# A change to a kernel

A Trainium2 kernel in Tile. Each change is traced through the code before it is run; then its result is given, and at the end why.

## The inputs

From the reference program:

~~~python
D_MODEL = 1024
BATCH = 1
SEQ = 512
DEPTH = 2
GRID_W = 64
CTX_LEN = 256
BLOCK_Q = 128
ROPE_THETA = 10000.0
EPS = 1e-6
NEG_INF = -1e30
N_BRANCH = 4
BRANCH_W = D_MODEL // N_BRANCH
HEAD_DIM = 64
A_HEADS = BRANCH_W // HEAD_DIM
A_Q_RANK = D_MODEL // 4
A_KV_RANK = D_MODEL // 8
A_NOPE = 64
A_ROPE = 32
A_V = BRANCH_W // A_HEADS
B_HEADS = BRANCH_W // HEAD_DIM
B_KV_HEADS = 2
WINDOW = 128
C_HEADS = BRANCH_W // HEAD_DIM
NA_KH = 8
NA_KW = 16
NA_QROWS = BLOCK_Q // GRID_W
D_HEADS = BRANCH_W // HEAD_DIM
D_KV_HEADS = 2
A_COLS = A_Q_RANK + A_KV_RANK + A_ROPE
B_COLS = (B_HEADS + 2 * B_KV_HEADS) * HEAD_DIM
C_COLS = 3 * C_HEADS * HEAD_DIM
D_COLS = (D_HEADS + 2 * D_KV_HEADS) * HEAD_DIM
IN_COLS = A_COLS + B_COLS + C_COLS + D_COLS
N_GROUPS = 4
EXPERTS_PER_GROUP = 8
N_EXPERTS = N_GROUPS * EXPERTS_PER_GROUP
TOP_K_IN_GROUP = 2
EXPERT_FF = D_MODEL // 4
MOE_BLOCK = 128
kernel_name = 'hybrid_gated_mixers_hier_moe_dit'
_drawn_inputs = setup_inputs
def setup_inputs(seed: int = 0) -> dict:
    key = jax.random.key(seed)
    keys = iter(jax.random.split(key, 40))
    L, D = DEPTH, D_MODEL
    def normal(shape, std=1.0):
        return std * jax.random.normal(next(keys), shape, jnp.float32)
    def dense(shape, fan_in, gain=1.0):
        return normal(shape, gain * fan_in ** -0.5)
    def norm_gain(shape):
        return 1.0 + normal(shape, 0.01)
    return {
        'x': normal((BATCH, SEQ, D)),
        'c': normal((BATCH, D)),
        'ctx': normal((BATCH, CTX_LEN, D)),
        'c_ctx': normal((D,)),
        'w_mod': dense((L, D, 6 * D), D, 0.5),
        'b_mod': normal((L, 6 * D), 0.01),
        'g_norm_mix': norm_gain((L, D)),
        'w_in': dense((L, D, IN_COLS), D),
        'g_q_a': norm_gain((L, A_Q_RANK)),
        'w_q_b': dense((L, A_Q_RANK, A_HEADS * (A_NOPE + A_ROPE)), A_Q_RANK),
        'g_kv_a': norm_gain((L, A_KV_RANK)),
        'w_kv_b': dense((L, A_KV_RANK, A_HEADS * (A_NOPE + A_V)), A_KV_RANK),
        'sink_b': normal((L, B_HEADS), 0.5),
        'rpb_c': normal((L, C_HEADS, 2 * NA_KH - 1, 2 * NA_KW - 1), 0.1),
        'g_q_d': norm_gain((L, HEAD_DIM)),
        'g_k_d': norm_gain((L, HEAD_DIM)),
        'w_gate': dense((L, N_BRANCH, D, D), D),
        'b_gate': normal((L, N_BRANCH, D), 0.01),
        'w_branch': dense((L, N_BRANCH, BRANCH_W, D), BRANCH_W),
        'w_out': dense((L, D, D), D),
        'g_norm_ffn': norm_gain((L, D)),
        'w_group': dense((L, D, N_GROUPS), D),
        'b_group': normal((L, N_GROUPS), 0.01),
        'w_router': dense((L, D, N_EXPERTS), D),
        'b_router': normal((L, N_EXPERTS), 0.01),
        'w_ff1': dense((L, N_EXPERTS, D, EXPERT_FF), D),
        'w_ff3': dense((L, N_EXPERTS, D, EXPERT_FF), D),
        'w_ff2': dense((L, N_EXPERTS, EXPERT_FF, D), EXPERT_FF),
        'g_final': norm_gain((D,)),
    }
def setup_inputs(seed=0):
    import zlib
    import numpy as np
    out = dict(_drawn_inputs(seed))
    spreads = {}
    factors = {'b_mod': 3.255,
     'g_norm_mix': 8.0,
     'g_q_a': 8.0,
     'g_kv_a': 8.0,
     'sink_b': 8.0,
     'rpb_c': 8.0,
     'g_q_d': 8.0,
     'g_k_d': 8.0,
     'b_gate': 8.0,
     'g_norm_ffn': 3.826,
     'b_group': 4.387,
     'b_router': 5.921,
     'g_final': 5.482}
    for name, (base, spread) in spreads.items():
        noise = np.random.default_rng([zlib.crc32(name.encode()), seed]).standard_normal(out[name].shape)
        drawn = base * np.exp(spread * noise) if base else spread * noise
        out[name] = jnp.asarray(drawn.astype(out[name].dtype))
    for name, factor in factors.items():
        out[name] = (out[name] * factor).astype(out[name].dtype)
    return out
~~~

## The kernel

This version passes the check below. Parts that the changes do not touch are left out, as marked.

~~~python
import math
from contextlib import ExitStack, nullcontext
import numpy as np
import concourse.bass as bass
import concourse.tile as tile
from concourse import mybir
F32 = mybir.dt.float32
F32R = mybir.dt.float32r
BF = mybir.dt.bfloat16
I32 = mybir.dt.int32
AF = mybir.ActivationFunctionType
ALU = mybir.AluOpType
# ... lines 13 to 15 left out
D = 1024
# ... lines 17 to 125 left out
        self.gen, self.deps, self.lat, self.slots, self.need = gen, deps, lat, slots, need
        self.on, self.done, self.t, self.ready = False, False, 0.0, 0.0
# ... lines 128 to 150 left out
        it.on = True
# ... lines 152 to 157 left out
        for cls, after in self.used:
# ... lines 159 to 204 left out
class Build:
# ... lines 206 to 208 left out
    def slot(self, dt=F32, name="slot"):
        if self.fl:
            self.fl.free -= 1
        return self.slots.tile([128, SLOT], dt, name=name, tag="slot", bufs=NSLOT)
# ... lines 213 to 227 left out
    def gslot(self, dt=F32, name="gslot"):
        return self.slots.tile([128, SLOT], dt, name=name, tag="gslot", bufs=NGSLOT)
# ... lines 230 to 233 left out
    def split(self, H, L, src, scale=None, eng=None):
        nc = self.nc
        if scale is None:
            nc.scalar.activation(H, src, AF.Copy)
            (eng or nc.vector).tensor_tensor(L, src, H.bitcast(F32), op=ALU.subtract)
        else:
            nc.scalar.activation(H, src, AF.Copy, scale=scale)
            nc.vector.scalar_tensor_tensor(L, src, scale, H.bitcast(F32), op0=ALU.mult, op1=ALU.subtract)
# ... lines 242 to 268 left out
    def rstd(self, ss, n, mul=None, add=None):
        o = self.tiny.tile([128, 8], F32, name="rs", tag="rs", bufs=6)
        if add is None:
            self.nc.vector.tensor_scalar(o[:, :n], ss, 1.0 if mul is None else mul, EPS, op0=ALU.mult, op1=ALU.add)
        else:
            self.nc.vector.tensor_scalar(o[:, :n], ss, add, EPS, op0=ALU.add, op1=ALU.add)
# ... lines 275 to 277 left out
    def run(self):
        tc, nc = self.tc, self.nc
        with ExitStack() as es:
            E = es.enter_context
            self.cst = E(tc.tile_pool(name="cst", bufs=1))
            self.tiny = E(tc.tile_pool(name="tiny", bufs=1))
            self.ps = E(tc.tile_pool(name="ps", bufs=1, space=PSUM))
            self.dram = E(tc.tile_pool(name="dram", bufs=1, space=DRAM))
            self.slots = E(tc.tile_pool(name="slots", bufs=1))
# ... lines 287 to 294 left out
    def setup(self):
# ... lines 296 to 304 left out
        self.oneb = c.tile([128, 128], BF, name="oneb")
        nc.vector.memset(self.oneb, 1.0)
        def rest():
# ... lines 308 to 311 left out
            self.trib = c.tile([128, 128], BF, name="trib")
        self.rest = rest
    def silu_c(self):
        nc = self.nc
        th = self.tiny.tile([128, 8, 2], F32, name="th0")
        nc.scalar.activation(th, self.cc, AF.Tanh, scale=0.5)
# ... lines 318 to 334 left out
    def mod_seg(self, l, q, new, use=None):
        nc = self.nc
        sl = self.gslot(name="mrow")
# ... lines 338 to 359 left out
    def mix_rows(self, l):
        nc = self.nc
        g = self.gslot(name="gmix")
        sh, A = ([self.slot(name="mixrow") for _ in range(2)] for _ in range(2))
        nc.sync.dma_start(g, bcast(self.a["g_mix"][l]))
        for r in range(2):
            nc.sync.dma_start(sh[r], bcast(self.modd[l][r, 0:D]))
            nc.sync.dma_start(A[r], bcast(self.modd[l][r, D:2 * D]))
            nc.vector.scalar_tensor_tensor(A[r], A[r], 1.0, g, op0=ALU.add, op1=ALU.mult)
        return sh, A
    def begin(self):
# ... lines 371 to 382 left out
        for t in range(6):
            junk = self.gslot(name="junk")
            ss = self.tiny.tile([128, 1], F32, name="ss", tag="ss", bufs=6)
            nc.scalar.activation(junk, x[t], AF.Square, scale=1.0 / 32.0, accum_out=ss)
            rs = self.rstd(ss, 1)
            nc.vector.tensor_scalar(x[t], x[t], rs[:, 0:1], None, op0=ALU.mult)
            tp = self.sps()
            for k in range(8):
                self.tr(tp[:, k * 128:(k + 1) * 128], x[t][:, k * 128:(k + 1) * 128])
            dst, n, t0 = (self.xT[0], 2, t * 128) if t < 4 else (self.xT[1], 4, t * 128 - 512)
            tp = tp.rearrange("p (k n) -> p k n", k=8)
            for i, d in enumerate(dst):
                if i % 2:
                    nc.vector.tensor_copy(d[:, :, t0:t0 + 128], tp[:, i * n:(i + 1) * n])
                else:
                    nc.scalar.activation(d[:, :, t0:t0 + 128], tp[:, i * n:(i + 1) * n], AF.Copy)
        parts = []
        for raw in raws:
            parts.append((self.slot(F32R, "wH"), self.slot(F32R, "wL")))
            self.split(*parts[-1], raw)
        self.unit2 = lambda hl, k: parts[k // 4][hl][:, (k % 4) * 256:(k % 4 + 1) * 256]
        self.mixc = [self.cst.tile([128, 8, 2], F32, name="mixc%d" % q) for q in range(2)]
        def columns(q, row):
            ps = self.bank()
            for c in range(2):
                self.tr(ps[:, c * 128:(c + 1) * 128], row[:, c * 128:(c + 1) * 128])
            v = ps[:, :256].rearrange("p (c g z) -> p g c z", c=2, g=4)[:, :, :, 0:2]
            out = self.mixc[q].rearrange("p (g c) r -> p g c r", c=2)
            g = gcol.rearrange("p (g c) -> p g c", c=2)
            for c in range(2):
                if q == 0:
                    nc.vector.tensor_copy(out[:, :, c], v[:, :, c])
                else:
                    nc.vector.scalar_tensor_tensor(out[:, :, c], v[:, :, c], 1.0, g[:, :, c, None].to_broadcast([128, 4, 2]),
                                                   op0=ALU.add, op1=ALU.mult)
        for q in (1, 0):
            for _ in self.mod_seg(0, q, self.slot, lambda row: columns(q, row)):
                pass
    def layer(self, l, x):
        tc, nc = self.tc, self.nc
        self.l, self.wc, self.LT = l, l == 0, LT[l]
        self.nt = 6 if self.wc else 4
        with ExitStack() as es:
            self.sm, self.nt1 = es.enter_context(tc.tile_pool(name=f"sm{l}", bufs=1, reuse_waits="tile")), NT1
            if l == 0:
                with tc.manual_schedule(engines={mybir.EngineType.SP, mybir.EngineType.PE}):
                    self.begin()
                    self.rest()
                self.mix = None, None
            with tc.manual_schedule(engines={mybir.EngineType.PE}):
                self.dense(x, *self.mix)
            if self.stop <= 10 * l + 3:
                return
        with ExitStack() as es:
            self.sm, self.nt1 = es.enter_context(tc.tile_pool(name=f"sn{l}", bufs=1, reuse_waits="tile")), 4
            with tc.manual_schedule(engines={mybir.EngineType.PE}):
                self.out_proj()
# ... lines 440 to 450 stand in the diff
        ss = self.tiny.tile([128, 1], F32, name="ss", tag="ss", bufs=6)
        nc.scalar.activation(out, x, AF.Square, scale=1.0 / 32.0, accum_out=ss)
        rs = self.rstd(ss, 1)
        nc.vector.scalar_tensor_tensor(out, x, rs[:, 0:1], gain, op0=ALU.mult, op1=ALU.mult)
        return rs
    def dense(self, x, sh, A):
        f = self.fl = Flow(NSLOT - 14 if self.l else NSLOT - 10, FILL[self.l])
        if self.l == 0:
            norms = self.norm0()
        else:
            norms = self.norm1(x, sh, A)
            self.filler(norms[:NG])
        f.norms = norms
        self.attention(norms)
        self.merge()
        E = mybir.EngineType
        with self.tc.manual_schedule(engines={E.DVE, E.Activation, E.Pool}):
            f.run(norms)
            if not f.fill.on:
                f.step(f.fill)
        f.run()
        self.fl = None
    def h_tiles(self):
        self.hlat = [[self.slot(F32R, "hT").rearrange("p (k n) -> p k n", k=2) for _ in range(4)] for _ in range(2)]
        self.hctx = [[self.slot(F32R, "hT").rearrange("p (k n) -> p k n", k=4) for _ in range(2)] for _ in range(2)]
    def norm0(self):
        nc, f = self.nc, self.fl
        self.h_tiles()
        sh, A = self.mixc
        def pair(k, r):
            n = (2, 4)[r]
            tiles = []
            for i in (k, k + 1):
                src = self.xT[r][i // n][:, i % n]
                H, L = ((self.hlat, self.hctx)[r][z][i // n][:, i % n] for z in range(2))
                a, b = A[:, i, r:r + 1], sh[:, i, r:r + 1]
                if i == k:
                    nc.vector.tensor_scalar(src, src, a, b, op0=ALU.mult, op1=ALU.add)
                    nc.scalar.activation(H, src, AF.Copy)
                else:
                    nc.scalar.activation(src, src, AF.Identity, scale=a, bias=b)
                    nc.scalar.activation(H, src, AF.Copy)
                tiles.append((L, src, H))
            def low():
                for L, src, H in tiles:
                    nc.vector.tensor_tensor(L, src, H.bitcast(F32), op=ALU.subtract)
                self.give((k + 1) % n == n - 1)
            return low
        def chain(r):
            last = None
            for k in range(0, 8, 2):
                low = pair(k, r)
                if last:
                    last()
                last = low
            last()
        def until(t):
            yield t, ()
        E = mybir.EngineType
        with self.tc.manual_schedule(engines={E.DVE, E.Activation, E.Pool}):
            chain(0)
            self.filler([])
            f.step(f.fill)
            chain(1)
        items = [f.item(until(t)) for t in (9500.0, 15500.0)]
        f.items += items
        f.fill.deps = items[:1]
        return items[:1] * 4 + items[1:] * 2
    def filler(self, deps):
        self.fl.fill = Item(self.gates(), deps, 0.0, 0, ())
    def norm1(self, x, sh, A):
        nc, l, f = self.nc, self.l, self.fl
        self.h_tiles()
        def row(t):
            if t >= 6:
# ... lines 526 to 536 stand in the diff
                for i in range(NAHEAD):
                    row(i)
            yield self.LT["row"] + self.LT["rows"] * t, ("S",)
            tp = self.sps()
            f.use("S", self.LT["norm"])
            for k in range(8):
                self.tr(tp[:, k * 128:(k + 1) * 128], self.h[t][:, k * 128:(k + 1) * 128])
            h, n, t0 = (self.hlat, 2, t * 128) if t < 4 else (self.hctx, 4, t * 128 - 512)
            tp = tp.rearrange("p (k n) -> p k n", k=8)
            part = [(h[0][i][:, :, t0:t0 + 128], h[1][i][:, :, t0:t0 + 128], tp[:, i * n:(i + 1) * n]) for i in range(8 // n)]
            for H, L, src in part:
                nc.scalar.activation(H, src, AF.Copy)
            row(t + NAHEAD)
            for H, L, src in part:
                nc.vector.tensor_tensor(L, src, H.bitcast(F32), op=ALU.subtract)
            self.give(1 + 2 * (t == 3 or t == 5 and l > 0))
            yield self.LT["norm"], ()
        f.items += [f.item(tile(t), need=()) for t in range(6)]
        return list(f.items)
    def hsl(self, hl, k, t0, n):
        if t0 < 512:
            return self.hlat[hl][k // 2][:, k % 2, t0:t0 + n]
        return self.hctx[hl][k // 4][:, k % 4, t0 - 512:t0 - 512 + n]
    def in_unit(self, u):
        eng = self.nc.gpsimd if u in UPOOL else None
        return self.unit(self.a["w_in"][self.l, u - 2].rearrange("p k n -> p (k n)"), 8, None, eng)
    def proj(self, W, t, n=256):
        ps = self.bank()
        self.mm3(ps[:, :n], [(self.hsl(0, k, t * 128, 128), self.hsl(1, k, t * 128, 128), W(0, k), W(1, k))
                               for k in range(8)])
        return ps
    def projT(self, W, c0, t0, n):
        ps = self.bank()
        c = slice(c0, c0 + 128)
        out = ps[:, :n]
        seen = lambda z, k: self.hsl(z, k, t0, n)
        if t0 == 0:
            seen = lambda z, k: self.hsl(z, k, t0, n).rearrange("p (r b c) -> p r b c", r=8, c=8)
            out = out.rearrange("p (b r c) -> p r b c", r=8, c=8)
        self.mm3(out, [(W(0, k)[:, c], W(1, k)[:, c], seen(0, k), seen(1, k)) for k in range(8)])
        return ps
    def nop(self, give=0, fn=None):
        self.give(give)
        if fn:
            fn()
        return
        yield
    def t1(self, name):
        return self.sm.tile([128, 256], F32, name=name, tag="t1", bufs=self.nt1)
    def rope(self, dst, src, C, S, h, rot):
        nc = self.nc
        n = h * rot
        t1, t2 = self.t1("r1"), self.t1("r2")
        v = lambda ap: ap.rearrange("p (h d) -> p h d", h=h)
        w = lambda ap: ap.rearrange("p h (r z c) -> p h r z c", r=2, z=2)
        nc.vector.tensor_tensor(v(t1[:, :n]), src, C, op=ALU.mult)
        for z in range(2):
            nc.vector.tensor_tensor(w(v(t2[:, :n]))[:, :, :, z], w(src)[:, :, :, 1 - z], w(S)[:, :, :, z], op=ALU.mult)
        nc.vector.tensor_tensor(dst, v(t1[:, :n]), v(t2[:, :n]), op=ALU.add)
    def transposed(self, srcs):
        tp = self.bank()
        for i, s in enumerate(srcs):
            self.tr(tp[:, i * 128:(i + 1) * 128], s)
        return tp[:, :len(srcs) * 128].rearrange("p (h n) -> p h n", n=128)
    def hi_lo_rows(self, q, src, scale):
        nc = self.nc
        nc.scalar.activation(q, src, AF.Copy, scale=scale)
        nc.vector.scalar_tensor_tensor(q[64:128], src[64:128], scale, q.bitcast(F32)[64:128],
                                       op0=ALU.mult, op1=ALU.subtract)
    def dup(self):
        return self.sm.tile([128, 3, 2, 64], F32, name="dup", tag="t2", bufs=NT2)
    def doubled(self, src, H):
        d = self.dup()
        self.nc.scalar.activation(d[:, :H], src[:, :, None, :].to_broadcast([128, H, 2, 64]), AF.Copy)
        return d
    def rope_doubled(self, src, C, S, H):
        d = self.dup()
        self.rope(d[:, :H, 0], src, C, S, H, 64)
        self.nc.scalar.activation(d[:, :H, 1], d[:, :H, 0], AF.Copy)
# ... lines 616 to 647 left out
    def grouped(self, u0, br, n, heads, extra=()):
# ... lines 649 to 663 left out
        def proj(hb, t):
# ... lines 665 to 673 left out
            nc.scalar.activation(hf.V[:, t], ps[:, 192:256], AF.Copy)
# ... lines 675 to 707 left out
    def branch_c(self):
        nc, f = self.nc, self.fl
        box, out = {}, []
        def qk(hb, part, t0, n):
# ... lines 712 to 714 left out
            for j in range(2):
                own, oth = slice(64 * j, 64 * j + 64), slice(64 - 64 * j, 128 - 64 * j)
                if part == 0:
                    q = hf.q(t0, n)
                    for d, s, m in ((0, 64, 448), (448, 0, 64)) if t0 == 0 else ((0, 0, n),):
                        d, s = slice(d, d + m), slice(s, s + m)
                        nc.scalar.activation(q[own, j, d], ps[own, s], AF.Copy, scale=-0.125)
# ... lines 722 to 725 left out
                for o in (own, oth):
                    nc.scalar.activation(kh[o, j], ps[own, :n], AF.Copy)
# ... lines 728 to 731 left out
        def val(t):
            ps = self.proj(box["u", 5], t)
            f.use("bk", self.LT["vacc"])
            for i in range(2):
                nc.scalar.activation(box[i].V[:, t], ps[:, 128 * i:128 * i + 128], AF.Copy)
            return
            yield
        def valT(i):
            ps = self.projT(box["u", 5], 128 * i, 0, 512)
            f.use("bk", self.LT["cacc"])
            vT = [self.t1("vT") for _ in range(2)]
            for z in range(2):
                nc.scalar.activation(vT[z], ps[:, 256 * z:256 * z + 256], AF.Copy)
# ... lines 745 to 747 left out
            nc.scalar.activation(box[i].V[:, 0:4], v, AF.Copy)
# ... lines 749 to 769 left out
    def head_norm(self, s, H):
        nc = self.nc
        q = self.t1("sq")[:, :H * 64].rearrange("p (h d) -> p h d", d=64)
        x = self.t1("xnh")[:, :H * 64].rearrange("p (h d) -> p h d", d=64)
        nc.scalar.activation(q, s, AF.Square)
        ss = self.tiny.tile([128, 4], F32, name="ssh", tag="ssh", bufs=4)
        nc.vector.tensor_reduce(ss[:, :H], q, axis=AX.X, op=ALU.add)
        r = self.rstd(ss[:, :H], H, 1.0 / 64.0)
        nc.vector.tensor_tensor(x, s, r[:, :H, None].to_broadcast([128, H, 64]), op=ALU.mult)
        return x
    def branch_d(self):
# ... lines 781 to 795 left out
        def heads(s, t, h0):
# ... lines 797 to 802 left out
            nc.scalar.activation(d[:, :H, 1], d[:, :H, 0], AF.Copy)
# ... lines 804 to 810 left out
    def branch_a(self):
# ... lines 812 to 838 left out
        def lat_norm(ps, n):
            junk = self.t1("sq")
            ss = self.tiny.tile([128, 1], F32, name="ss", tag="ss", bufs=6)
            nc.scalar.activation(junk[:, :n], ps[:, :n], AF.Square, scale=n ** -0.5, accum_out=ss)
            r = self.rstd(ss, 1)
            x = self.t1("xnh")
# ... lines 845 to 850 left out
        def latent(t):
# ... lines 852 to 858 left out
            d = self.t1("kr4")[:, :128].rearrange("p (z c) -> p z c", z=4)
            s = ps[:, 128:160]
            if t < 4:
                self.rope(d[:, 0:1], s[:, None, :], self.rope_a[:, t, 0][:, None], self.rope_a[:, t, 1][:, None], 1, 32)
                nc.scalar.activation(d[:, 1:4], d[:, 0:1].to_broadcast([128, 3, 32]), AF.Copy)
            else:
                nc.scalar.activation(d, s[:, None, :].to_broadcast([128, 4, 32]), AF.Copy)
# ... lines 866 to 874 left out
            nc.scalar.activation(self.KR[:, sl], v[:, 1], AF.Copy)
# ... lines 876 to 881 left out
        def qup(hb, t):
# ... lines 883 to 890 left out
            d4 = self.t1("qr4").rearrange("p (h z c) -> p h z c", h=2, z=4)
            if t < 4:
                b = lambda z: self.rope_a[:, t, z][:, None, :].to_broadcast([128, 2, 32])
                self.rope(d4[:, :, 0], v[:, :, 64:96], b(0), b(1), 2, 32)
                nc.scalar.activation(d4[:, :, 1:4], d4[:, :, 0:1].to_broadcast([128, 2, 3, 32]), AF.Copy)
            else:
                nc.scalar.activation(d4, v[:, :, None, 64:96].to_broadcast([128, 2, 4, 32]), AF.Copy)
# ... lines 898 to 903 left out
        def kup(hb, t):
# ... lines 905 to 912 left out
            nc.scalar.activation(hf.V[:, t].rearrange("p (h d) -> p h d", d=64), v[:, :, 64:128], AF.Copy)
# ... lines 914 to 964 left out
    def values(self, br, n, hb, box, g, see, groups, PT):
# ... lines 966 to 968 left out
        at = [(gi, i, kt) for gi, grp in enumerate(groups) for i, kt in enumerate(grp)]
        at = at[-2:-1] + at[:-2] + at[-1:]
# ... lines 971 to 977 left out
        oT = self.t1("oT")
# ... lines 979 to 992 left out
    def bias_c(self, hb):
        bt = self.slot(name="bt")
        self.nc.gpsimd.dma_start(bt, self.a["rpb"][self.l, hb])
        self.nc.scalar.activation(bt, bt, AF.Copy, scale=-1.0)
        return bt.rearrange("p (j w k) -> p j w k", j=2, w=2)
    def scores(self, br, hb, box, j, g, qi, see, groups, PT):
# ... lines 999 to 1023 left out
        else:
# ... lines 1025 to 1031 left out
            nc.vector.tensor_tensor_reduce(out=S[:, lo:512], in0=S[:, lo:512], in1=bias, op0=ALU.add,
                                           op1=ALU.min, scale=1.0, scalar=m0, accum_out=m)
# ... lines 1034 to 1040 left out
        sm = self.tiny.tile([128, 1], F32, name="sum", tag="sum", bufs=4)
        nc.scalar.activation(Pt[:, :n], S[:, lo:768], AF.Exp, scale=-1.0, bias=m, accum_out=sm)
# ... lines 1043 to 1049 left out
        for gi, grp in enumerate(groups):
# ... lines 1051 to 1059 left out
            nc.scalar.activation(PT[gi][:, i0:i0 + w, qi * 128:(qi + 1) * 128], v, AF.Copy)
        f.left["P"] += 1
    def gates(self):
# ... lines 1063 to 1068 left out
        for i in range(32):
            n, m = ORDER[i // 8], i % 8
            if segs and i % 2 == 1:
                yield from self.mod_seg(*segs.pop(0), self.gslot)
            H, L = self.load_split(self.a["w_gate"][l, n, m].rearrange("p k n -> p (k n)"), self.gslot, eng=GE and nc.gpsimd)
            v = lambda s: s.rearrange("p (k n) -> p k n", k=8)
            H, L = v(H), v(L)
            for t0, tn in [(0, 512), (512, 256)][:1 + self.wc]:
# ... lines 1077 to 1087 left out
                nc.scalar.activation(th[:, :tn], G[:, :tn], AF.Tanh, scale=0.5, bias=hb[:, n, m:m + 1])
# ... lines 1089 to 1091 left out
    def merge(self):
# ... lines 1093 to 1104 left out
        def load(n):
# ... lines 1106 to 1120 left out
            box[n] = o, self.unit(self.a["w_br"][l, n].rearrange("p k n -> p (k n)"), 2, self.gslot)
# ... lines 1122 to 1168 left out
    def out_proj(self):
# ... lines 1170 to 1173 left out
        self.x1 = [None] * self.nt
        for t in order:
            self.x1[t] = self.sm.tile([128, D], F32, name="x1", tag="x1", bufs=self.nt)
            nc.sync.dma_start(self.x1[t], self.xsrc[t])
        g2 = self.gslot(name="g2")
        nc.gpsimd.dma_start(g2, bcast(self.a["g_ffn"][l]))
        gt1, A2, sh2 = [], [], []
        for r in range(ng):
            t = self.row_tile("gt1", 2, r)
            nc.vector.tensor_scalar(t, t, 0.5, None, op0=ALU.mult)
            gt1.append(t)
            sh2.append(self.row_tile("sh2", 3, r))
            t = self.row_tile("sc2", 4, r)
            nc.vector.scalar_tensor_tensor(t, t, 1.0, g2, op0=ALU.add, op1=ALU.mult)
            A2.append(t)
        yl, yc = self.ysplit
        ysl = lambda z, k, t: ((yl[k // 4 * 2 + t // 2] if t < 4 else yc[k // 4])[z]
                               [:, k % 4, t % 2 * 128:t % 2 * 128 + 128])
        wA, cst = self.router(ng)
        self.tk = self.sm.tile([128, 120 + self.nt * 128], F32, name="tk", tag="tk")
        nc.gpsimd.dma_start(self.tk, self.a["toks"][:, :120 + self.nt * 128])
        self.toks = self.tk[:, 120:]
        self.pt = self.sm.tile([128, self.nt, 2], BF, name="pt2", tag="pt2")
        nc.gpsimd.tensor_copy(self.pt, self.tk[:, 120 - 2 * self.nt:120].rearrange("p (t c) -> p t c", c=2))
        self.R = self.sm.tile([128, self.nt, 32], F32, name="R", tag="R")
        self.wp = self.sm.tile([128, self.nt, 3, 32], BF, name="wp", tag="wp")
        self.h2d = self.dram.tile([self.nt * 128, D], F32, name=f"h2d{l}")
        self.M = []
        def quarter(i, t):
            W, x, cs = self.wo[i], self.x1[t], slice(i * 256, (i + 1) * 256)
            ps = self.bank()
            terms = [(ysl(0, k, t), ysl(1, k, t), W(0, k), W(1, k)) for k in range(8)]
            early = i == 0 and t in order[:4]
            if early:
                self.mm3(ps[:, :256], terms[:4], True, False)
                f.use("bk", 9000.0)
                yield 3600.0, ()
                b = f.busy["bk"]
                b[b.index(max(b))] = f.clk
            else:
                self.mm3(ps[:, :256], terms[:4], True, False)
            f.use("bk", self.LT["x"])
            self.mm3(ps[:, :256], terms[4:], False, True)
            tmp = self.t1("xtmp")
            nc.vector.tensor_tensor(tmp, ps[:, :256], gt1[t // 4][:, cs], op=ALU.mult)
            nc.vector.tensor_tensor(x[:, cs], x[:, cs], tmp, op=ALU.add)
        def turn(t):
            hT[t] = self.gslot(name="xT").rearrange("p (k n) -> p k n", k=8)
            h2, ss = part[t] = self.gslot(name="h2"), self.tiny.tile([128, 2], F32, name="ss2", tag="ss2", bufs=2)
            tp = self.sps()
            f.use("S", self.LT["h2T"])
# ... lines 1225 to 1249 stand in the diff
            nc.scalar.activation(hT[t][:, 6:8], tp, AF.Copy)
            yield self.LT["h2"], ("bk",)
            lg = self.bank()
            f.use("bk", self.LT["tps"])
# ... lines 1254 to 1261 stand in the diff
        f.items.append(load)
        for i in range(2):
            f.items += [f.item(quarter(i, t), need=("bk",)) for t in order]
        f.items.append(con)
        q2 = {t: f.item(quarter(2, t), deps=[load], need=("bk",)) for t in order}
        if QM:
            f.items += q2.values()
        t = 0
        for n in RB[l]:
            lt = self.sm.tile([128, n, 36], F32, name="lt", tag="lt")
            posts = []
            for i in range(n):
                u = order[t + i]
                q3 = f.item(quarter(3, u), deps=[load], need=("bk",))
                tr = f.item(turn(u), deps=[q2[u]], lat=self.LT["x1"], need=("S",))
                posts.append(f.item(post(u, lt[:, i]), deps=[tr, q3, con]))
                f.items += ([] if QM else [q2[u]]) + [tr, q3, posts[-1]]
            t += n
            f.items.append(f.item(self.route(t - n, n, lt, t == self.nt), deps=posts))
        f.run()
        self.fl = None
    def w_out(self, half):
        for i in (2 * half, 2 * half + 1):
            self.wo[i] = self.unit(self.a["w_out"][self.l, i].rearrange("p k n -> p (k n)"), 8)
    def triangle(self):
        if self.l == 0:
            tri = self.gslot(name="tri")[:, :128]
            self.nc.gpsimd.dma_start(tri, self.a["tri"])
            self.nc.vector.tensor_copy(self.trib, tri)
    def router(self, ng):
        nc, l = self.nc, self.l
        cols = self.sm.tile([128, 1 + 2 * ng, 8], F32, name="rcol", tag="rcol")
        col = lambda v: v.rearrange("(k p) -> p k", p=128)
        nc.gpsimd.dma_start(cols[:, 0], col(self.a["g_ffn"][l]))
        wr = self.gslot(name="wr")
        w = lambda i: wr[:, 288 * i:288 * i + 288].rearrange("p (k n) -> p k n", k=8)
        nc.gpsimd.dma_start(w(0), self.a["w_r"][l])
        br = self.sm.tile([128, 36], F32, name="brr", tag="brr")
        nc.gpsimd.dma_start(br, bcast(self.a["b_r"][l]))
        ws = self.gslot(name="ws")
        self.ones = ws[:, 576:704]
        nc.gpsimd.memset(self.ones, 1.0)
        wA, cst = [], []
        for r in range(ng):
            sh, sc = cols[:, 1 + 2 * r], cols[:, 2 + 2 * r]
            nc.gpsimd.dma_start(sh, col(self.modd[l][r, 3 * D:4 * D]))
            nc.gpsimd.dma_start(sc, col(self.modd[l][r, 4 * D:5 * D]))
            nc.vector.scalar_tensor_tensor(sc, sc, 1.0, cols[:, 0], op0=ALU.add, op1=ALU.mult)
            bc = lambda v: v[:, :, None].to_broadcast([128, 8, 36])
            nc.gpsimd.tensor_tensor(w(1 + r), w(0), bc(sc), op=ALU.mult)
            s = ws[:, 288 * r:288 * r + 288].rearrange("p (k n) -> p k n", k=8)
            nc.gpsimd.tensor_tensor(s, w(0), bc(sh), op=ALU.mult)
            wA.append(w(1 + r))
            cst.append((s, self.sm.tile([128, 36], F32, name="rcst", tag="rcst", bufs=2), br))
        return wA, cst
    def router_const(self, wA, cst):
        for r, (s, out, br) in enumerate(cst):
            ps = self.bank()
            self.fl.use("bk", self.LT["tps"])
            for k in range(8):
                self.mat(ps[:, :36], self.ones, s[:, k], start=k == 0, stop=k == 7)
            self.nc.vector.tensor_tensor(out, ps[:, :36], br, op=ALU.add)
            cst[r] = out
            if r + 1 < len(cst):
                yield 0.0, ("bk",)
    def route(self, t0, n, lt, last):
        nc, f = self.nc, self.fl
        V = nc.vector
        sm = lambda nm, *sh, dt=F32: self.sm.tile([128] + list(sh), dt, name=nm, tag="r" + nm)
        bc = lambda ap, m: ap[:, :, None].to_broadcast([128, n, m])
        g, e = lt[:, :, 0:4], lt[:, :, 4:36]
        rev, rev4 = (self.tk[:, None, 0:m].to_broadcast([128, n, m]) for m in (32, 4))
        gm, gd, gx, gi = sm("gm", n), sm("gd", n, 4), sm("gx", n, 4), sm("gi", n)
        V.tensor_reduce(gm, g, axis=AX.X, op=ALU.max)
        V.tensor_tensor(gd, g, bc(gm, 4), op=ALU.subtract)
        ge, gw = sm("ge", n, 4), sm("gw", n)
        nc.scalar.activation(ge, gd, AF.Exp)
        V.scalar_tensor_tensor(gx, gd, 0.0, rev4, op0=ALU.is_equal, op1=ALU.mult)
        V.tensor_reduce(gi, gx, axis=AX.X, op=ALU.max)
        V.tensor_tensor(gx, rev4, bc(gi, 4), op=ALU.not_equal)
        I, v = sm("I", 2, n), sm("v", 2, n)
        rt = self.gslot(name="rt")[:, :128 * n].rearrange("p (k n e) -> p k n e", k=4, n=n)
        em, c, oh = rt[:, 0], rt[:, 1], rt[:, 2:4]
        for i in range(n):
            q = lambda ap: ap[:, i].rearrange("p (a b) -> p a b", a=4)
            V.scalar_tensor_tensor(q(em), gx[:, i, :, None].to_broadcast([128, 4, 8]), -BIG, q(e), op0=ALU.mult, op1=ALU.add)
        for k in range(2):
            V.tensor_reduce(v[:, k], em, axis=AX.X, op=ALU.max)
            V.tensor_tensor(c, em, bc(v[:, k], 32), op=ALU.is_equal)
            V.tensor_tensor(c, c, rev, op=ALU.mult)
            V.tensor_reduce(I[:, k], c, axis=AX.X, op=ALU.max)
# ... lines 1353 to 1359 stand in the diff
        V.tensor_tensor(ex, v[:, 1], v[:, 0], op=ALU.subtract)
        nc.scalar.activation(ex, ex, AF.Exp)
        yield self.LT["route"], ("bk",)
        ps = self.bank()
        f.use("bk", self.LT["tps"])
        pv = ps[:, :32 * n].rearrange("p (n e) -> p n e", n=n)
        for i in range(n):
            for j in range(t0 + i):
                self.mat(pv[:, i], self.oneb, self.M[j], start=j == 0, stop=False)
            self.mat(pv[:, i], self.trib, M[:, i], start=t0 + i == 0, stop=True)
        if t0 == 0:
            self.jobs = self.experts()
        jobs = self.jobs
        if last:
            pc = self.bank()
            f.use("bk", self.LT["tps"])
            for j, m in enumerate(self.M):
                self.mat(pc[:, :32], self.oneb, m, start=j == 0, stop=j == len(self.M) - 1)
        with self.tc.manual_schedule(engines={mybir.EngineType.DVE}) if last else nullcontext():
            V.scalar_tensor_tensor(self.R[:, t0:t0 + n], M, -1000.0, pv, op0=ALU.mult, op1=ALU.add)
            jobs[0].prep(t0, n)
            if last:
                self.xg = [self.sm.tile([128, D], F32, name="xg", tag="rows", bufs=3) for i in range(2)]
                for x in self.xg:
                    nc.gpsimd.memset(x, 0.0)
                self.nx = 0
                yield self.LT["rank"], ("bk",)
                jobs[0].index()
                jobs[0].fetch()
                self.overflow_count(pc[:, :32])
            jobs[1].prep(t0, n)
            if last:
                yield 0.0, ("bk",)
                jobs[1].index()
        V.tensor_reduce(gw, ge, axis=AX.X, op=ALU.add)
        V.reciprocal(gw, gw)
        V.tensor_scalar(den, ex, 1.0, None, op0=ALU.add)
        V.reciprocal(den, den)
        w = sm("w", 2, n)
        V.scalar_tensor_tensor(w[:, 0], den, 0.5, gw, op0=ALU.mult, op1=ALU.mult)
        V.tensor_tensor(w[:, 1], w[:, 0], ex, op=ALU.mult)
        for k in range(2):
            V.tensor_tensor(oh[:, k], oh[:, k], bc(w[:, k], 32), op=ALU.mult)
        W = oh[:, 0]
        V.tensor_tensor(W, W, oh[:, 1], op=ALU.add)
        for i in range(3):
            q = self.wp[:, t0:t0 + n, i]
            nc.scalar.activation(q, W, AF.Copy)
            if i < 2:
# ... lines 1409 to 1443 left out
    def pairs(self, jobs):
# ... lines 1445 to 1466 left out
        for i in range(self.nt):
            x = self.slot(name="x")
            self.add(i, 128, *prev, x)
            self.x1[i] = x
    def gather(self, ix, n):
# ... lines 1472 to 1475 left out
        else:
            xg = self.gslot(name="xge")
# ... lines 1478 to 1482 left out
    def turned(self, xg, nz):
        nc = self.nc
        s = slice(0, 64 * nz)
        xT = self.gslot(name="xT").rearrange("p (k n) -> p k n", k=8)
        def step(q):
            tp = self.bank().rearrange("p (k n) -> p k n", k=4)
            for i in range(4):
                nc.tensor.transpose(tp[:, i, s], xg[s, (4 * q + i) * 128:(4 * q + i + 1) * 128], self.ident[s, s])
            nc.scalar.activation(xT[:, 4 * q:4 * q + 4, s], tp[:, :, s], AF.Copy)
# ... lines 1492 to 1497 left out
    def overflow_count(self, cnt):
        nc = self.nc
        V = nc.vector
        over = self.gslot(name="over")[:, :352].rearrange("p (e n) -> p e n", e=32)
# ... lines 1502 to 1507 left out
    def overflow_list(self):
        nc = self.nc
        V = nc.vector
        sm = lambda shape, nm, dt=F32: self.sm.tile(shape, dt, name=nm, tag=nm)
        io = self.iota[0:32]
        ps = self.bank()
        for j, M in enumerate(self.M):
            nc.tensor.matmul(ps[0:32, 0:64], M, self.oneb[:, 0:64], start=j == 0, stop=j == len(self.M) - 1)
# ... lines 1516 to 1521 left out
        nbb = sm([32, 64], "nbb", BF)
# ... lines 1523 to 1528 left out
        has = self.gslot(name="has")[0:32, 0:264].rearrange("p (a b) -> p a b", a=24)
# ... lines 1530 to 1536 left out
        valb = sm([32, 72], "ovvb", BF)
# ... lines 1538 to 1559 left out
    def products(self, W, xT, nz=2):
# ... lines 1561 to 1564 left out
        def h(k):
# ... lines 1566 to 1571 left out
            if k == 7:
                H = box["h"]
                th = self.t1("eth")
                nc.scalar.activation(th[s], H[s, :256], AF.Tanh, scale=0.5)
                V.scalar_tensor_tensor(th[s], th[s], 1.0, H[s, :256], op0=ALU.add, op1=ALU.mult)
                box["g"] = self.t1("gg")
                V.tensor_tensor(box["g"][s], th[s], H[s, 256:], op=ALU.mult)
        def t():
            gT = box["gT"] = self.t1("gT").rearrange("p (k n) -> p k n", k=2)
            tp = self.bank().rearrange("p (k n) -> p k n", k=4)
            for i in range(2):
                nc.tensor.transpose(tp[:, i, s], box["g"][s, i * 128:(i + 1) * 128], self.ident[s, s])
            nc.scalar.activation(gT[:, :, s], tp[:, 0:2, s], AF.Copy)
# ... lines 1585 to 1594 left out
    def result(self, Y, job, n):
# ... lines 1596 to 1599 left out
        yL, yH = self.gslot(F32R, "yeL"), self.gslot(F32R, "yeH")
        G, y = self.gt2[0], self.gslot(name="ye")
        if self.wc:
            nc.scalar.activation(y[s], G[s], AF.Copy, scale=con[0][s])
            V.scalar_tensor_tensor(y[s], self.gt2[1][s], con[1][s], y[s], op0=ALU.mult, op1=ALU.add)
            G = y
        to = self.gslot(F32R, "to")[:, :self.nt * 128]
# ... lines 1607 to 1612 left out
    def add(self, t, n, to, yH, yL, out=None):
# ... lines 1614 to 1620 left out
        nc.vector.tensor_tensor(self.x1[t] if out is None else out, self.x1[t], ps, op=ALU.add)
    def combine(self):
        nc, l = self.nc, self.l
        if l < NL - 1:
            x2d = self.dram.tile([NTOK, D], F32, name=f"x2d{l}")
            self.xsrc = [x2d[t * 128:(t + 1) * 128] for t in range(6)]
            for t in range(6):
                nc.sync.dma_start(self.xsrc[t], self.x1[t])
            return self.x1
        gf = self.sm.tile([128, D], F32, name="gf", tag="rows", bufs=3)
        nc.gpsimd.dma_start(gf, bcast(self.a["g_fin"][0]))
        for t in range(self.nt):
            o = self.slot(name="o")
            self.normed2(self.x1[t], o, gf)
            nc.sync.dma_start(self.out[0, t * 128:(t + 1) * 128], o)
class Pair:
    def __init__(self, b, p, W, le=None, lr=None, nz=2):
        self.b, self.p, self.W, self.le, self.lr, self.nz = b, p, W, le, lr, nz
    def prep(self, t0=0, n=None):
# ... lines 1640 to 1642 left out
        if t0 == 0:
            self.at = b.sm.tile([128, nt, 2, 64], BF, name="at", tag="at", bufs=2)
        at = self.at
# ... lines 1646 to 1655 left out
        self.wx = b.sm.tile([128, nt, 3, nz], BF, name="wx", tag="wx")
        oh = b.sm.tile([128, 32], F32, name="ohx", tag="ohx")
        pr = b.gslot(name="prx")
# ... lines 1659 to 1723 left out
                if self.nz == 1 and i >= 2:
                    w = W[z, i] = W[z, i - 2]
                else:
                    w = W[z, i] = b.slot(name="e%d" % i)
                nc.gpsimd.indirect_dma_start(out=w, out_offset=None, in_=w13 if i < 4 else w2,
                                             in_offset=bass.IndirectOffsetOnAxis(ap=wi, axis=0))
            return W[z, i]
        if self.nz == 2:
            for i in range(6):
                for z in range(2):
                    load(z, i)
        return load
class Half:
    def __init__(self, b, kind):
        self.b, self.kind = b, kind
    def alloc(self, part):
        b, kind = self.b, self.kind
        s = lambda nm: b.slot(F32R, nm)
        h2 = lambda ap: ap.rearrange("p (h n) -> p h n", h=2)
        h1 = lambda ap: ap.rearrange("p (h n) -> p h n", h=1)
        if "v" in part and not hasattr(self, "V"):
            self.V = b.sm.tile([128, 6, 64 if kind == "g" else 128], F32, name="V", tag="V", bufs=NV)
        if "q" in part:
            sq, self.sc = h2(s("sq")), s("sc")
            self._q = [sq, h2(self.sc[:, 0:512])]
            if kind == "a":
                self.sd = s("sd")
                self._qr = [h2(s("qr")), h2(self.sd[:, 512:1024])]
        if "k" in part:
            sc = self.sc
            if kind == "g":
                sk = s("sk")
                self._k = [[h1(sk[:, 0:512]), h1(sc[:, 512:768])], [h1(sk[:, 512:1024]), h1(sc[:, 768:1024])]]
            else:
                kh, kl = s("kh"), s("kl")
                sd = self.sd if kind == "a" else s("sd")
                self._k = [[h2(kh), h2(sc[:, 512:1024])], [h2(kl), h2(sd[:, 0:512])]]
    def _tok(self, pair, t0, n):
        return pair[0][:, :, t0:t0 + n] if t0 < 512 else pair[1][:, :, t0 - 512:t0 - 512 + n]
    def q(self, t0, n):
        return self._tok(self._q, t0, n)
    def qr(self, t0, n):
        return self._tok(self._qr, t0, n)
    def k(self, hl, t0, n):
        return self._tok(self._k[hl], t0, n)
    def kh(self, hl, j, t0, n):
        return self.k(hl, t0, n)[:, j if self.kind != "g" else 0]
    def v(self, j, t):
# ... lines 1772 to 1783 stand in the diff
NV = 2
NT1 = 8
NT2 = 3
GE = False
UPOOL = (3,)
FILL = (0.8, 0.4)
WINDOW = 80
ORDER = (1, 0, 2, 3)
PEX = 2
PRE = (26, 26)
LT = (dict(row=300.0, rows=3000.0, norm=3000.0, evac=2000.0, bacc=1300.0, bt=2200.0, dacc=5148.0, dt=3600.0, lacc=2000.0, lt=2990.0, uacc=1500.0,
          ut=2200.0, kacc=1350.0, kt=1300.0, cacc=3750.0, vacc=1050.0, tps=1800.0, tps2=1208.0, S=4500.0, Sb=500.0, T=5100.0,
          Tc=800.0, pt=268.0, pv=1000.0, oacc=479.0, gacc=900.0, merge=3000.0, th=8000.0, mod=1500.0,
          load=6000.0, x=1980.0, h2=536.0, h2T=1725.0, x1=1100.0, x2=1200.0, rank=800.0, route=5250.0),
      dict(row=180.0, rows=3000.0, norm=3900.0, evac=2000.0, bacc=1950.0, bt=1320.0, dacc=2860.0, dt=3600.0, lacc=2000.0, lt=3887.0, uacc=1500.0,
          ut=2200.0, kacc=1148.0, kt=1300.0, cacc=3750.0, vacc=1050.0, tps=1800.0, tps2=2588.0, S=5850.0, Sb=500.0, T=5100.0,
          Tc=800.0, pt=383.0, pv=1690.0, oacc=479.0, gacc=900.0, merge=3000.0, th=4800.0, mod=1500.0,
          load=6000.0, x=1980.0, h2=536.0, h2T=1984.0, x1=1100.0, x2=1200.0, rank=800.0, route=9450.0))
def kernel(**inputs):
    import concourse.bacc as _bacc
    import concourse.tile as _tile
    from concourse.bass_utils import run_bass_kernel_spmd as _run
    nc = _bacc.Bacc("TRN2", target_bir_lowering=False, num_devices=1)
    arrays, aps = {}, {}
    for name, v in prep(**{k: np.asarray(v) for k, v in inputs.items()}).items():
        v = np.ascontiguousarray(v)
        arrays[f"in_{name}_dram"] = v
        aps[name] = nc.dram_tensor(f"in_{name}_dram", v.shape, mybir.dt.from_np(v.dtype), kind="ExternalInput").ap()
    out = nc.dram_tensor("out_0_dram", (1, SEQ, D), F32, kind="ExternalOutput").ap()
    with _tile.TileContext(nc) as tc:
        Build(tc, aps, out).run()
    r = _run(nc, [arrays], core_ids=[0])
    return r.results[0]["out_0_dram"]
~~~

## The check

Each version is built for the chip and then run in the instruction-level simulator with its race detector on. The run must end, and the outputs must be finite and agree with the reference within bounds. A version can fail by a data race, a semaphore race, a deadlock, NaN or inf, wrong values, a read of memory that it has not written, or a refusal by the build. The simulator fills memory that was never written with NaN and refuses most reads of bytes that still belong to an earlier tile. Tile gives a tile its slot at its first write; tiles of one tag take their slots in the order in which the code first writes them, while other ready work may be reordered; a deadlock over slots is found when the kernel is built.

## Change 1, to the kernel above

~~~diff
--- before.py
+++ after.py
@@ -440,11 +440,13 @@
             if self.stop == 10 * l + 4:
                 return
             return self.moe()
-    def stat(self, x, t):
+    def stat(self, x, t, A):
         nc = self.nc
         h = self.h[t] = self.slot(name="h")
         ss = self.tiny.tile([128, 1], F32, name="ss", tag="ss", bufs=6)
-        nc.scalar.activation(h, x[t], AF.Square, scale=1.0 / 32.0, accum_out=ss)
+        junk = self.gslot(name="junk")
+        nc.scalar.activation(junk, x[t], AF.Square, scale=1.0 / 32.0, accum_out=ss)
+        nc.vector.tensor_tensor(h, x[t], A[t // 4], op=ALU.mult)
         self.rs[t] = self.rstd(ss, 1)
     def normed2(self, x, out, gain):
         nc = self.nc
@@ -526,11 +528,10 @@
                 return
             for i in range(t, min(t + 2, 6)):
                 if i not in self.rs:
-                    self.stat(x, i)
+                    self.stat(x, i, A)
             h = self.h[t]
-            nc.vector.scalar_tensor_tensor(h, x[t], self.rs[t][:, 0:1], A[t // 4], op0=ALU.mult, op1=ALU.mult)
+            nc.vector.scalar_tensor_tensor(h, h, self.rs[t][:, 0:1], sh[t // 4], op0=ALU.mult, op1=ALU.add)
             self.give(1)
-            (nc.gpsimd if t in POOLN else nc.vector).tensor_tensor(h, h, sh[t // 4], op=ALU.add)
         def tile(t):
             if t == 0:
                 self.h, self.rs = {}, {}
@@ -1225,25 +1226,18 @@
             for k in range(6):
                 self.tr(tp[:, k * 128:(k + 1) * 128], self.x1[t][:, k * 128:(k + 1) * 128])
             nc.scalar.activation(hT[t][:, 0:6], tp[:, :768].rearrange("p (k n) -> p k n", k=6), AF.Copy)
-            nc.scalar.activation(h2[:, :768], self.x1[t][:, :768], AF.Square, scale=1.0 / 32.0, accum_out=ss[:, 0:1])
+            nc.scalar.activation(tp[:, :768], self.x1[t][:, :768], AF.Square, scale=1.0 / 32.0, accum_out=ss[:, 0:1])
             return
             yield
         def norm2(t, h2, rs):
-            x, r = self.x1[t], t // 4
-            if t in H2P:
-                nc.scalar.activation(h2, x, AF.Copy, scale=rs[:, 0:1])
-                nc.gpsimd.tensor_tensor(h2, h2, A2[r], op=ALU.mult)
-            else:
-                nc.vector.scalar_tensor_tensor(h2, x, rs[:, 0:1], A2[r], op0=ALU.mult, op1=ALU.mult)
-            (nc.gpsimd if t in POOLP else nc.vector).tensor_tensor(h2, h2, sh2[r], op=ALU.add)
+            nc.vector.scalar_tensor_tensor(h2, h2, rs[:, 0:1], sh2[t // 4], op0=ALU.mult, op1=ALU.add)
             nc.scalar.dma_start(self.h2d[t * 128:(t + 1) * 128], h2)
         def post(t, lt):
             x, r = self.x1[t], t // 4
             h2, ss = part[t]
-            nc.scalar.activation(h2[:, 768:], x[:, 768:], AF.Square, scale=1.0 / 32.0, accum_out=ss[:, 1:2])
+            nc.scalar.activation(self.t1("xsq"), x[:, 768:], AF.Square, scale=1.0 / 32.0, accum_out=ss[:, 1:2])
             rs = self.rstd(ss[:, 0:1], 1, add=ss[:, 1:2])
-            if not H2L:
-                norm2(t, h2, rs)
+            nc.vector.tensor_tensor(h2, x, A2[r], op=ALU.mult)
             yield self.LT["x2"], ("bk",)
             tp = self.transposed([x[:, k * 128:(k + 1) * 128] for k in (6, 7)])
             f.use("bk", self.LT["tps"])
@@ -1254,8 +1248,7 @@
             for k in range(8):
                 self.mat(lg[:, :36], hT[t][:, k], wA[r][:, k], start=k == 0, stop=k == 7)
             nc.vector.scalar_tensor_tensor(lt, lg[:, :36], rs[:, 0:1], cst[r], op0=ALU.mult, op1=ALU.add)
-            if H2L:
-                norm2(t, h2, rs)
+            norm2(t, h2, rs)
         hT, part = {}, {}
         load = f.item(self.nop(0, lambda: self.w_out(1)))
         con = f.item(self.router_const(wA, cst), lat=self.LT["row"], need=("bk",))
@@ -1353,7 +1346,7 @@
             V.tensor_tensor(oh[:, k], rev, bc(I[:, k], 32), op=ALU.is_equal)
             if k == 0:
                 V.scalar_tensor_tensor(em, oh[:, 0], -BIG, em, op0=ALU.mult, op1=ALU.add)
-        M = self.sm.tile([128, n, 32], BF, name="M", tag="M", bufs=2)
+        M = self.sm.tile([128, n, 32], BF, name="M", tag="M", bufs=len(RB[self.l]))
         V.tensor_tensor(M, oh[:, 0], oh[:, 1], op=ALU.add)
         self.M += [M[:, i] for i in range(n)]
         ex, den = sm("ex", n), sm("den", n)
@@ -1772,12 +1765,9 @@
         return self.V[:, t, 0:64] if self.kind == "g" else self.V[:, t, 64 * j:64 * j + 64]
 NSLOT = 30
 QM = False
-H2L = True
-H2P = ()
-RB = ((3, 3), (2, 2))
-POOLP = (0, 1, 2, 3, 4, 5)
+RB = ((3, 2, 1), (3, 1))
 MORDER = ("h h h h c c h h c c h h g a a c t c", "h h h h c c h h h h g a a c t c")
-NAHEAD, POOLN, NG = 2, (1, 2, 3, 4, 5), 6
+NAHEAD, NG = 2, 6
 NGSLOT = 6
 NPT = 6
 NP = 3
~~~

### Trace

**Step 1. Hunks in order.**
- `stat`: takes `A`; adds a `gslot` tile `junk`; `h` is first written by a VectorE multiply.
- `row`: passes `A`; one VectorE instruction finishes `h`; the Pool add goes.
- `turn`: Square's output moves from `h2[:, :768]` to PSUM `tp[:, :768]`.
- `norm2`: one VectorE instruction, then the store.
- `post`: Square goes to `t1("xsq")`; `h2 = x*A2` is written here; `norm2` is always called at the end.
- `M`: `bufs=len(RB[self.l])`.
- Constants: `RB` becomes `((3, 2, 1), (3, 1))`; `H2L`, `H2P`, `POOLP` and `POOLN` go.

**Step 2. Arithmetic of `stat` and `row`.** Old: `(x*rs)*A + sh`. New: `h = x*A`, then `h*rs + sh`. At t=0, `row(0)` calls `stat` for 0 and 1, and `row(1)` adds 2. `row(3)` adds 4, using `A[1]`. `row(5)` finds 5 already present. Each `self.rs[t]` is set in `stat` before `row` reads it. Only rounding changes. All operands are SBUF fp32, and `rs[:, 0:1]` is a [P,1] scalar. The in-place `h` has identical input and output patterns, so no element is overwritten before its own read.

**Step 3. Can `junk` in `stat` deadlock?** Norms run under `manual_schedule(engines={E.DVE, E.Activation, E.Pool})`, so a blocked Square would stop ACT. `junk` has one accessor and frees at once. Printed gate code takes `gslot` tiles only as filler, whose item has `norms[:NG]`, all six norm tiles, as deps. Earlier holders are layer 0's expert tiles and `gmix`; their readers produce `x[t]` and `A`, and do not depend on the new `junk`. The six-slot ring can therefore advance. The slot counters see one `self.slot` in `stat` and one `self.give(1)` in `row`, as before. `x[t]` is now released earlier, and `A` no later.

**Step 4. `turn`, PSUM as scratch.** `tp` comes from `sps()`; `norm1` fills 8*128 = 1024 fp32 columns of such a tile, so 768 fit. The Square reads SBUF and writes 4-byte values to PSUM, which ScalarE may do. Its write follows `nc.scalar.activation(hT[t][:, 0:6], tp[:, :768]...)`, and Tile tracks that WAR pair. The next PE user of the banks waits for the tile's release, which now includes the Square. No later instruction wants the old `tp` values. `turn` depends on `q2[u]`, and quarters 0 and 1 stand earlier in `f.items`, so x1 columns 0 to 767 should be final.

**Step 5. Does that longer hold on `tp` close a cycle?** The Square's `accum_out` needs an `ss2` tile, with bufs=2. The third turn's Square waits for the first `post` to run `rstd`, which needs `quarter(3)` on the in-order PE. The list order is `q2, tr, q3, post` per token, and `q3` waits only for `load` and a bank. The cycle would need later S tiles to stand before the first token's `q3` on PE. The Flow picker and S count are left out, but the printed item order places `q3[a]` two tokens ahead of turn c. Nothing printed produces the cycle; some risk remains.

**Step 6. `h2` now takes its slot in `post`.** Each turn first writes one `gslot` tile (`hT`) instead of two. Suppose `wr`, `ws`, `rt` and three `hT` tiles are live: 6 of 6. Then `h2` for the first token waits. Its `lg` matmuls read `hT` and `wA`, not `h2`, so that `hT` releases and `h2` gets a slot. PE does not depend on VectorE's `h2` write. VectorE is outside manual order here, so `rstd` and the `lt` write can pass the waiting multiply. After that `norm2` reads `h2`, `rs` and `sh2`, and the store releases it.

**Step 7. Bytes of `post`.** `x[:, 768:]` is 256 columns and `t1` is [128, 256], so the shapes match. The `t1` ring has 4 bufs in this pool, and `xsq` has no reader. `ss[:, 1:2]` is written before `rstd` reads it. Columns 0 to 1023 of `h2` are all written by `tensor_tensor(h2, x, A2[r])`, after `q3` through the deps. `sh2[t // 4]` keeps `r`'s value. The ACT-queue store reads `h2` by a tracked dependency.

**Step 8. `M` ring.** `self.M` keeps slices of every group until `pc` and `overflow_list` read them. Layer 0 has three groups, and two bufs would block the third; bufs is 3. Layer 1 has two groups and bufs 2. Growth is small, with `M` at most 3*32*2 = 192 bytes.

**Step 9. Groups of n = 1.** The sums are 3+2+1 = 6 and 3+1 = 4, so `t == self.nt` holds only for the last group. Layer 0's final route has t0=5: `mat(pv[:, 0], oneb, M[0], start=True)`, then j=1..4, then `trib` with `start=False, stop=True`. The middle route has t0=3, n=2: its two column groups in one bank are serial, so the second start does not disturb unfinished sums. `prep(5, 1)` completes ranges 0:3, 3:5, 5:6; its body is partly left out. The shapes [128,1], [128,1,4] and broadcasts over n=1 are ordinary.

**Step 10. Overlapping routes: can the third route's first part precede the second's second part?** Yes: `yield self.LT["route"]` is 5250, and one post may finish sooner. Tags `rge` and `rex` have one buf. `ge3` and `ex3` wait for reads of `ge2` and `ex2` in route 2's tail. Those reads need only route 2's own tiles. PE's rank matmuls for route 2 need `M`, not `ge3`. `M3` comes from `oh` in `rt` and does not need `ge3` or `ex3`. `lt3`, one buf, waits for route 2's reads, which all lie before its first yield. No circle appears while VectorE may reorder.

**Step 11. Can the last route overtake the previous one?** Then `jobs[0].index()` would use incomplete preps. Both routes wait the same 5250 (or 9450) and ask for a bank, and the earlier one starts first and stands first in `f.items`. Its resumption should come first. Inside the last route's VectorE manual block, `R` reads `pv` and `M`, and `prep` and `index` build on `R`, with no wait on the delayed `ge` or `ex`.

**Step 12. Removed names.** The printed uses of `H2L`, `H2P`, `POOLP` and `POOLN` are all removed. The removed Pool and ACT instructions carried only waits for `h` and `h2`, which Tile regenerates for VectorE.

**Step 13. Weighing.** No certain fault was found. The riskiest new access is the Square into `tp`, ordered after the `hT` copy by Tile's tracking and legal as an fp32 ScalarE write. The riskiest schedule change is the single-token final route over one-buffer tags; it is kept free of a cycle because `M` does not depend on `ge` or `ex`. If the forecast is wrong, a slot deadlock is the likeliest failure. The forecast is a pass.

Verdict before the run: it passes the check (chance of passing: 77 in 100).

### Result

The version passed the check. It also gave the right result on a Trainium2 chip.

## Why change 1 passed

A near version deadlocked:

~~~text
DeadlockException: Deadlock detected!
Tile M_9797 (needed by I-9798, InstTensorTensor from kernel.py::1350) is waiting for a slot of tag 'M' (without tag= or offset=, a tile's tag is its name) of pool 'sn0' (bufs=2); all of that tag's slots are held by M_9486, M_9729.
If the tiles on a line above must be live at the same time, raise bufs= for their tag or give some of them another tag.
  line 1803, in kernel: with _tile.TileContext(nc) as tc:
~~~

From that version to this one:

~~~diff
--- before.py
+++ after.py
@@ -1347,5 +1347,5 @@
             if k == 0:
                 V.scalar_tensor_tensor(em, oh[:, 0], -BIG, em, op0=ALU.mult, op1=ALU.add)
-        M = self.sm.tile([128, n, 32], BF, name="M", tag="M", bufs=2)
+        M = self.sm.tile([128, n, 32], BF, name="M", tag="M", bufs=len(RB[self.l]))
         V.tensor_tensor(M, oh[:, 0], oh[:, 1], op=ALU.add)
         self.M += [M[:, i] for i in range(n)]
~~~

The easiest place to break was the `M` ring. `RB` goes from `((3, 3), (2, 2))` to `((3, 2, 1), (3, 1))`, so layer 0 runs `route` three times, each time writing a new `M` tile. `self.M += [M[:, i] for i in range(n)]` keeps every slice. The last route reads them all: `self.mat(pv[:, i], self.oneb, self.M[j], ...)` takes j from 0 to 4 at t0=5, and the `pc` loop and `overflow_list` run over the whole list. The first two tiles therefore cannot be released before the third exists.

`bufs=len(RB[self.l])` gives layer 0 three slots and layer 1 two, one for each route. The near version differs only in `bufs=2`. Its message says `M_9797`, needed by the `InstTensorTensor` that is `V.tensor_tensor(M, oh[:, 0], oh[:, 1], op=ALU.add)`, waits in pool `sn0` while `M_9486` and `M_9729` hold all slots. That is the third group of layer 0. The rule that tiles live together need that many bufs, or another tag for some of them, is in the message; how many are live comes from the code. The kernel before the change was safe with two bufs because each layer had two groups.

The trace in hindsight. The forecast was right. Step 8 decided it: "Layer 0 has three groups, and two bufs would block the third; bufs is 3", which the near version's message confirms for `sn0`. Step 12 is false in "carried only waits for `h` and `h2`": the removed Pool adds also read `sh[t // 4]` and `sh2[r]`, so they carried waits for those rows too; the new VectorE instructions read the same rows. The pass settles the doubt left open in Step 5 about the Flow picker, and shows that this build found no slot cycle in Steps 3, 6 and 10. Steps 5 and 11 leaned on the picker, and Step 9 on the body of `prep`, all left out.

To carry over. When a change splits work into more groups, and each group's tile stays in a list that the last group reads, check that the tag's bufs is at least the number of groups in every layer.
